# Two-block transformer: attention with convolution, gated feed-forward, attention with pooling, squared-ReLU feed-forward

A Trainium2 kernel in Tile, and a series of changes to it. Each change is traced through the code, then its result is given.

The kernel runs two transformer blocks over 256 tokens, the first with 16 extra meta tokens. `load_unit` streams weight blocks through `nc.sync` and splits each into a high and a low part, and in most groups `ws_group` or `ws1_group` multiplies those parts with split activations into four PSUM banks from `bank()`. Side work such as norms, softmax heads, convolution norms and pooling is written as generators in two `lanes`; each `tick()` after a weight unit advances the front generator of each lane by one step, going on to the next one in the same tick if it ends, and `drain()` runs them to their end. Large activations share the `act` tag with 14 slots, and small rows share `sm`. The framework derives semaphores from the tracked reads and writes of each tile in code order, so a read waits only for writes that the code places before it.

## The inputs

The reference program's inputs, by name, type and shape:

~~~text
x: float32 [1, 256, 2048]
meta: float32 [16, 2048]
norm_mix: float32 [1, 2048]
w_in: float32 [1, 2048, 6152]
b_f: float32 [1, 8]
conv_w: float32 [1, 3, 1024]
out_gain: float32 [1, 2048]
w_out: float32 [1, 2048, 2048]
norm_ffn: float32 [1, 2048]
w_gate: float32 [1, 2048, 5632]
w_up: float32 [1, 2048, 5632]
w_down: float32 [1, 5632, 2048]
final_norm: float32 [2048]
positions_2: int32 [1, 256]
w_in_2: float32 [1, 2048, 8192]
w_pool_2: float32 [1, 4, 256, 256]
pool_scale_2: float32 [1, 1024]
w_branch_attn_2: float32 [1, 1024, 2048]
w_branch_pool_2: float32 [1, 1024, 2048]
w_out_2: float32 [1, 2048, 2048]
ln_mix_g_2: float32 [1, 2048]
ln_mix_b_2: float32 [1, 2048]
w_ff1_2: float32 [1, 2048, 8192]
w_ff2_2: float32 [1, 8192, 2048]
ln_ff_g_2: float32 [1, 2048]
ln_ff_b_2: float32 [1, 2048]
~~~

## The kernel

This version passes the check below.

~~~python
import numpy as np
from contextlib import ExitStack
import concourse.bass as bass
import concourse.tile as tile
from concourse import mybir
from concourse._compat import with_exitstack
F32 = mybir.dt.float32
F32R = mybir.dt.float32r
I32 = mybir.dt.int32
AF = mybir.ActivationFunctionType
OP = mybir.AluOpType
AX = mybir.AxisListType
PSUM = bass.MemoryType.PSUM
P = 128
D = 2048
KD = D // P
SEQ = 256
META = 16
T1 = SEQ + META
H = 8
DFF = 5632
DFF2 = 8192
EPS = 1e-6
LN_EPS = 1e-5
NEG = -1e30
SCALE = 128.0 ** -0.5
ALPHA = 2.0 ** 0.25
WINDOWS = (2, 4, 8, 16)
TWO_PI = 2.0 * np.pi
C_NMIX, C_CONV, C_GAIN, C_NFFN, C_NFIN, C_PSC, C_LNG, C_LNB, C_BF, N_PAR = (
    0, 16, 40, 56, 72, 88, 96, 112, 128, 129)
K_ID, K_ONE, K_FRQ, K_SGN, N_CST = 0, 128, 256, 257, 258
M_1, M_2, M_CNT, N_1, N_2, N_MSK = 0, 416, 800, 416, 768, 1184
def _split_2pi():
    parts, rest = [], TWO_PI
    for _ in range(2):
        e = np.floor(np.log2(rest))
        unit = 2.0 ** (e - 11)
        c = np.floor(rest / unit) * unit
        parts.append(float(c))
        rest -= c
    parts.append(float(np.float32(rest)))
    return parts
@with_exitstack
def block_kernel(ctx: ExitStack, tc: tile.TileContext, xT, params, cst, invc, msk, positions,
                 w_in, w_out, w_gate, w_up, w_down, w_in2, w_pool, w_ba, w_bp, w_out2,
                 w_ff1, w_ff2, ln_g, ln_b, out):
    nc = tc.nc
    UK = 2
    wraw = ctx.enter_context(tc.tile_pool(name="wraw", bufs=4))
    whi = ctx.enter_context(tc.tile_pool(name="whi", bufs=4))
    wlo = ctx.enter_context(tc.tile_pool(name="wlo", bufs=4))
    cp = ctx.enter_context(tc.tile_pool(name="cp", bufs=1))
    act = ctx.enter_context(tc.tile_pool(name="act", bufs=14))
    sm = ctx.enter_context(tc.tile_pool(name="sm", bufs=15))
    ev = ctx.enter_context(tc.tile_pool(name="ev", bufs=6))
    tiny = ctx.enter_context(tc.tile_pool(name="tiny", bufs=8))
    psm = ctx.enter_context(tc.tile_pool(name="psm", bufs=6, space=PSUM))
    pss = ctx.enter_context(tc.tile_pool(name="pss", bufs=2, space=PSUM))
    uid = [0]
    def nm(s):
        uid[0] += 1
        return f"{s}_{uid[0]}"
    def big(shape, dt=F32, s="big"):
        return act.tile(shape, dt, tag="act", name=nm(s))
    def small(n=SEQ, s="sm", dt=F32, p=P):
        return sm.tile([p, n], dt, tag="sm", name=nm(s))
    def evac(n=SEQ, s="ev"):
        return ev.tile([P, n], F32, tag="ev", name=nm(s))
    def bank(s="pm"):
        return psm.tile([P, 512], F32, tag="pm", name=nm(s))
    def side(s="ps"):
        return pss.tile([P, 512], F32, tag="ps", name=nm(s))
    mm = nc.tensor.matmul
    END = object()
    V, S, G = nc.vector, nc.scalar, nc.gpsimd
    def tables(name, after=None):
        if after is None:
            return S.preload_act_table_set(name)
        with tc.issue_after(after.ins):
            return S.preload_act_table_set(name)
    loaded = tables("natural_log_exp_and_others")
    lanes = ([], [])
    newest = [None]
    def product(*a, **k):
        newest[0] = mm(*a, **k)
    def tick():
        for lane in lanes:
            while lane:
                with tc.issue_after(newest[0].ins):
                    if next(lane[0], END) is not END:
                        break
                    lane.pop(0)
    def drain():
        while any(lanes):
            tick()
    def load_unit(w, k0, nk, c0, n=512, apart=False):
        r = wraw.tile([P, nk, n], F32, tag="wr", name=nm("wr"))
        h = whi.tile([P, nk, n], F32R, tag="wh", name=nm("wh"))
        lo = wlo.tile([P, nk, n], F32R, tag="wl", name=nm("wl"))
        src = w[k0 * P:(k0 + nk) * P, c0:c0 + n].rearrange("(k p) f -> p k f", p=P)
        for k in ([slice(i, i + 1) for i in range(nk)] if apart else [slice(0, nk)]):
            nc.sync.dma_start(r[:, k], src[:, k])
            S.copy(h[:, k], r[:, k])
            V.tensor_sub(lo[:, k], r[:, k], h[:, k].bitcast(F32))
        return h, lo
    def ws_group(w, c0, xs, K, stagger=0):
        ps = [bank() for _ in range(4)]
        def products(f, k0, wh, wl):
            for kk in range(UK):
                k = k0 + kk
                x = xs[k // 4][:, k % 4]
                s = slice(f * P, (f + 1) * P)
                product(ps[f], wh[:, kk, s], x.rearrange("p a t -> p (a t)"), start=(k == 0), stop=False)
                product(ps[f][:, :SEQ], wl[:, kk, s], x[:, 0], start=False, stop=(k == K - 1))
        end = []
        for k0 in range(0, K, UK):
            wh, wl = load_unit(w, k0, UK, c0)
            if k0 >= K - stagger * UK:
                end.append((k0, wh, wl))
                continue
            for f in range(4):
                products(f, k0, wh, wl)
            tick()
        for f in range(4 if end else 0):
            for unit in end:
                products(f, *unit)
        return ps
    def fold(ps):
        t = evac(s="fb")
        S.copy(t, ps[:, SEQ:])
        V.tensor_add(t, ps[:, :SEQ], t)
        return t
    def split_to(dst, src, n=None):
        S.copy(dst[:, 0], src)
        V.tensor_sub(dst[:, 1], src, dst[:, 0].bitcast(F32))
    def split_scaled(dst, src, g):
        S.activation(dst[:, 0], src, AF.Copy, scale=g)
        V.scalar_tensor_tensor(dst[:, 1], src, g, dst[:, 0].bitcast(F32), op0=OP.mult, op1=OP.subtract)
    def newton_rsqrt(dst, v, n, p=P):
        r = small(n, "rr", p=p)
        with tc.issue_after(loaded.ins):
            S.activation(r, v, AF.Ln)
        last = S.activation(r, r, AF.Exp, scale=-0.5)
        a = small(n, "ra", p=p)
        V.scalar_tensor_tensor(a, r, -0.5, r, op0=OP.mult, op1=OP.mult)
        V.tensor_mul(a, a, v)
        V.scalar_tensor_tensor(dst, a, 1.5, r, op0=OP.add, op1=OP.mult)
        return last
    def rsqrt(dst, src, mul, eps, n, p=P):
        v = small(n, "rv", p=p)
        V.tensor_scalar(v, src, mul, eps, op0=OP.mult, op1=OP.add)
        return newton_rsqrt(dst, v, n, p)
    par = cp.tile([P, N_PAR], F32, name="par")
    cs = cp.tile([P, N_CST], F32, name="cs")
    mk = cp.tile([P, N_2], F32, name="mk")
    ident = cs[:, K_ID:K_ID + P]
    ones = cs[:, K_ONE:K_ONE + P]
    xs1 = []
    sums1 = []
    made1 = []
    xr0 = big([P, 4, T1], s="xr")
    def fetch_x(xr, c, k, n):
        src = xT[(4 * c + k) * P:(4 * c + k + n) * P, :].rearrange("(k p) t -> p k t", p=P)
        nc.sync.dma_start(xr[:, k:k + n], src)
    def load_x(c):
        if c == 0:
            xr = xr0
            fetch_x(xr, c, 2, 2)
        else:
            xr = big([P, 4, T1], s="xr")
            fetch_x(xr, c, 0, 4)
        xc = big([P, 4, 2, T1], F32R, s="xs")
        for k in range(4):
            split_scaled(xc[:, k], xr[:, k], par[:, C_NMIX + 4 * c + k:C_NMIX + 4 * c + k + 1])
        xs1.append(xc)
        sq = big([P, 4, T1], s="sq")
        made = G.tensor_mul(sq, xr, xr)
        made1.append(made)
        if c == 0:
            sums1.append(sq)
            with tc.issue_after(made.ins):
                nc.gpsimd.dma_start(cs, cst)
                nc.gpsimd.dma_start(mk[:, :N_1], msk[:, M_1:M_1 + N_1])
        else:
            G.tensor_add(sums1[0], sums1[0], sq)
    nc.sync.dma_start(par, params)
    fetch_x(xr0, 0, 0, 2)
    rs1 = cp.tile([P, T1], F32, name="rs1")
    acc = cp.tile([P, SEQ], F32, name="acc")
    rope = cp.tile([P, 2, 2, SEQ], F32, name="rope")
    def norm1():
        yield
        for h in (2, 1):
            G.tensor_add(sums1[0][:, :h], sums1[0][:, :h], sums1[0][:, h:2 * h])
        yield
        yield
        pq = side()
        mm(pq[:, :T1], ones, sums1[0][:, 0], start=True, stop=True)
        last1.append(rsqrt(rs1, pq[:, :T1], 1.0 / D, EPS, T1))
    last1 = []
    def ws1_group(c0, t0, first=False):
        n = T1 - t0
        ps = [bank() for _ in range(4)]
        for k0 in range(0, KD, UK):
            wh, wl = load_unit(w_in, k0, UK, c0, apart=first and k0 == 0)
            if first and k0 // UK in (0, 2, 3):
                load_x(len(xs1))
            if first and k0 == 0:
                load_x(1)
            for f in range(4):
                for kk in range(UK):
                    k = k0 + kk
                    s = slice(f * P, (f + 1) * P)
                    xh, xl = xs1[k // 4][:, k % 4, 0, t0:], xs1[k // 4][:, k % 4, 1, t0:]
                    product(ps[f][:, :n], wh[:, kk, s], xh, start=(k == 0), stop=False)
                    product(ps[f][:, :n], wh[:, kk, s], xl, start=False, stop=False)
                    product(ps[f][:, :n], wl[:, kk, s], xh, start=False, stop=(k == KD - 1))
            if first and k0 == 12:
                lanes[0].append(norm1())
            tick()
        return ps
    q1 = big([P, H, SEQ], s="q1")
    k1 = big([P, H, T1], s="k1")
    def scale_q():
        for h in range(H):
            V.tensor_mul(q1[:, h], q1[:, h], rs1[:, META:])
            if h % 2:
                yield
    for g in range(2):
        for f, ps in enumerate(ws1_group(g * 512, META, first=(g == 0))):
            S.activation(q1[:, g * 4 + f], ps[:, :SEQ], AF.Copy, scale=SCALE)
    drain()
    lanes[1].append(scale_q())
    loaded = tables("trig_and_small", last1[0])
    pi = small(SEQ, "pi", I32)
    nc.gpsimd.dma_start(pi, bass.AP(tensor=positions.tensor, offset=positions.offset, ap=[[0, P], [1, SEQ]]))
    ang = small(s="ang")
    V.tensor_copy(ang, pi)
    V.tensor_scalar_mul(ang, ang, cs[:, K_FRQ:K_FRQ + 1])
    MAGIC = 1.5 * 2.0 ** 23
    kk_ = small(s="kk")
    V.tensor_scalar(kk_, ang, float(np.float32(1.0 / TWO_PI)), MAGIC, op0=OP.mult, op1=OP.add)
    V.tensor_scalar_add(kk_, kk_, -MAGIC)
    kh = small(s="kh")
    V.tensor_scalar(kh, kk_, 1.0 / 2048, MAGIC, op0=OP.mult, op1=OP.add)
    V.tensor_scalar(kh, kh, -MAGIC, 2048.0, op0=OP.add, op1=OP.mult)
    V.tensor_sub(kk_, kk_, kh)
    for c in _split_2pi():
        for part in (kh, kk_):
            V.scalar_tensor_tensor(ang, part, -c, ang, op0=OP.mult, op1=OP.add)
    lim = float(np.nextafter(np.float32(np.pi), np.float32(0)))
    V.tensor_scalar(ang, ang, lim, -lim, op0=OP.min, op1=OP.max)
    cos, sin = rope[:, 0, 0], rope[:, 0, 1]
    S.activation(cos, ang, AF.Abs)
    V.tensor_scalar(cos, cos, -1.0, float(np.float32(np.pi / 2)), op0=OP.mult, op1=OP.add)
    with tc.issue_after(loaded.ins):
        S.activation(sin, ang, AF.Sin)
        last = S.activation(cos, cos, AF.Sin)
    loaded = tables("natural_log_exp_and_others", last)
    V.tensor_scalar_mul(sin, sin, cs[:, K_SGN:K_SGN + 1])
    for g in range(2):
        for f, ps in enumerate(ws1_group(1024 + g * 512, 0)):
            V.tensor_mul(k1[:, g * 4 + f], ps[:, :T1], rs1)
    wfr = tiny.tile([P, KD, H], F32, tag="wfr", name="wfr", bufs=1)
    with tc.issue_after(made1[0].ins):
        nc.gpsimd.dma_start(wfr, w_in[:, 6144:6152].rearrange("(k p) f -> p k f", p=P))
    wf = big([P, KD, P], F32R, s="wf")
    G.memset(wf.bitcast(F32), 0.0)
    cr = []
    sel = big([H, H, P], F32R, s="sel")
    v1m = cp.tile([META, H, P], F32, name="v1m")
    cq = cp.tile([P, 2, H], F32, name="cq")
    def forget():
        S.copy(wf[:, :, 0:H], wfr)
        V.tensor_sub(wf[:, :, 32:32 + H], wfr, wf[:, :, 0:H].bitcast(F32))
        S.copy(sel, ident[0:H, 0:H].unsqueeze(2).to_broadcast([H, H, P]))
        yield
        pf = side()
        for k in range(KD):
            for a in range(2):
                mm(pf[:, :T1], wf[:, k], xs1[k // 4][:, k % 4, a], start=(k == 0 and a == 0),
                   stop=(k == KD - 1 and a == 1))
        yield
        f0 = small(T1, "f0", p=H)
        S.copy(f0, pf[32:32 + H, :T1])
        f1 = small(T1, "f1", p=H)
        V.tensor_add(f1, pf[0:H, :T1], f0)
        V.tensor_mul(f1, f1, rs1[0:H])
        V.tensor_scalar_add(f1, f1, par[0:H, C_BF:C_BF + 1])
        fe = small(T1, "fe", p=H)
        S.activation(fe, f1, AF.Abs)
        S.activation(fe, fe, AF.Exp, scale=-1.0)
        fz = small(T1, "fz", p=H)
        V.tensor_scalar_add(fz, fe, 2.0)
        V.reciprocal(fz, fz)
        V.tensor_mul(fz, fz, fe)
        fz2 = small(T1, "fz2", p=H)
        V.tensor_mul(fz2, fz, fz)
        fp = small(T1, "fp", p=H)
        V.tensor_scalar_mul(fp, fz2, 1.0 / 17)
        for n in (15, 13, 11, 9, 7, 5, 3):
            V.scalar_tensor_tensor(fp, fp, 1.0 / n, fz2, op0=OP.add, op1=OP.mult)
        V.scalar_tensor_tensor(fp, fp, 1.0, fz, op0=OP.add, op1=OP.mult)
        V.tensor_scalar_mul(fp, fp, 2.0)
        lf = small(T1, "lf", p=H)
        V.scalar_tensor_tensor(lf, f1, 0.0, fp, op0=OP.min, op1=OP.subtract)
        cc = small(T1, "cc", p=H)
        one8 = small(T1, "one8", p=H)
        V.memset(one8, 1.0)
        V.tensor_tensor_scan(cc, one8, lf, 0.0, op0=OP.mult, op1=OP.add)
        cr.extend(small(T1, "cr", F32R, p=H) for _ in range(2))
        S.activation(cr[0], cc, AF.Copy, scale=-1.0)
        V.scalar_tensor_tensor(cr[1], cc, -1.0, cr[0].bitcast(F32), op0=OP.mult, op1=OP.subtract)
        for _ in range(8):
            yield
        for i in range(2):
            pt = side()
            nc.tensor.transpose(pt[:, :H], cc[:, META + i * P:META + (i + 1) * P], ident[0:H, 0:H])
            V.tensor_copy(cq[:, i], pt[:, :H])
    lanes[0].append(forget())
    v1 = big([P, 2, H, P], s="v1")
    def turn_v(h, vT):
        yield
        pt = side()
        nc.tensor.transpose(pt[:, 0:P], vT[:, META:META + P], ident)
        nc.tensor.transpose(pt[:, P:2 * P], vT[:, META + P:], ident)
        nc.tensor.transpose(pt[:META, 2 * P:3 * P], vT[:, 0:META], ident)
        S.copy(v1[:, :, h], pt[:, :2 * P].rearrange("p (a d) -> p a d", a=2))
        V.tensor_copy(v1m[:, h], pt[:META, 2 * P:3 * P])
    for g in range(2):
        for f, ps in enumerate(ws1_group(2048 + g * 512, 0)):
            vT = evac(T1, "vT")
            V.tensor_mul(vT, ps[:, :T1], rs1)
            lanes[1].append(turn_v(g * 4 + f, vT))
    ys = [big([P, 4, 2, SEQ], F32R, s="ys") for _ in range(4)]
    def group_norm(o, sq, gi):
        pg = side()
        mm(pg[:, :SEQ], ones, sq, start=True, stop=True)
        r = small(s="grs")
        rsqrt(r, pg[:, :SEQ], 1.0 / P, EPS, SEQ)
        V.scalar_tensor_tensor(o, o, par[:, C_GAIN + gi:C_GAIN + gi + 1], r, op0=OP.mult, op1=OP.mult)
        split_to(ys[gi // 4][:, gi % 4], o)
    def heads1():
        for h in range(H):
            ps_ = []
            for i in range(2):
                n = META + (i + 1) * P
                s = side()
                mm(s[:, :n], q1[:, h, i * P:(i + 1) * P], k1[:, h, :n], start=True, stop=False)
                for a in range(2):
                    mm(s[:, :n], sel[:, h], cr[a][:, :n], start=False, stop=(a == 1))
                p = small(T1, "p")[:, :n]
                m0 = M_1 + i * 144
                V.scalar_tensor_tensor(p, s[:, :n], cq[:, i, h:h + 1], mk[:, m0:m0 + n],
                                       op0=OP.add, op1=OP.add)
                mx = tiny.tile([P, 1], F32, tag="t1", name=nm("mx"))
                V.tensor_reduce(mx, p, axis=AX.X, op=OP.max, negate=True)
                l = tiny.tile([P, 1], F32, tag="t1", name=nm("l"))
                S.activation(p, p, AF.Exp, bias=mx, accum_out=l)
                V.reciprocal(l, l)
                V.tensor_scalar_mul(p, p, l)
                ps_.append(p)
            yield
            yield
            turned = []
            for i in range(2):
                p = ps_[i]
                pt = side()
                for j in range(i + 1):
                    nc.tensor.transpose(pt[:, j * P:(j + 1) * P], p[:, META + j * P:META + (j + 1) * P], ident)
                nc.tensor.transpose(pt[:META, 2 * P:3 * P], p[:, :META], ident)
                t = small(SEQ, "pT")
                S.copy(t[:, :(i + 1) * P], pt[:, :(i + 1) * P])
                tm = small(P, "pTm")
                V.tensor_copy(tm[:META], pt[:META, 2 * P:3 * P])
                turned.append((t, tm))
            yield
            po = side()
            for i in range(2):
                t, tm = turned[i]
                o = po[:, i * P:(i + 1) * P]
                for j in range(i + 1):
                    mm(o, v1[:, j, h], t[:, j * P:(j + 1) * P], start=(j == 0), stop=False)
                mm(o, v1m[:, h], tm[:META], start=False, stop=True)
            o = small(s="o1")
            S.copy(o, po[:, :SEQ])
            sq = small(s="sq1")
            S.activation(sq, po[:, :SEQ], AF.Square)
            yield
            group_norm(o, sq, h)
            yield
    lanes[0].append(heads1())
    def conv_norm(o, sq, gi):
        group_norm(o, sq, gi)
        yield
    T2 = SEQ + 2
    for g in range(2):
        gu = big([P, 2, 4, T2], s="gu")
        gc, u = gu[:, 0], gu[:, 1]
        for f, ps in enumerate(ws1_group(4096 + g * 512, META - 2)):
            V.tensor_mul(gc[:, f], ps[:, :T2], rs1[:, META - 2:])
        for f, ps in enumerate(ws1_group(5120 + g * 512, META - 2)):
            V.tensor_mul(u[:, f], ps[:, :T2], rs1[:, META - 2:])
            V.tensor_mul(u[:, f], u[:, f], gc[:, f])
        cv = gc[:, :, :SEQ]
        for f in range(4):
            w = [par[:, C_CONV + j * 8 + g * 4 + f:C_CONV + j * 8 + g * 4 + f + 1] for j in range(3)]
            S.activation(cv[:, f], u[:, f, 0:SEQ], AF.Copy, scale=w[0])
            V.scalar_tensor_tensor(cv[:, f], u[:, f, 1:SEQ + 1], w[1], cv[:, f], op0=OP.mult, op1=OP.add)
            V.scalar_tensor_tensor(cv[:, f], u[:, f, 2:SEQ + 2], w[2], cv[:, f], op0=OP.mult, op1=OP.add)
            V.tensor_mul(cv[:, f], cv[:, f], rs1[:, META:])
        for f, ps in enumerate(ws1_group(3072 + g * 512, META)):
            o = small(s="oc")
            V.tensor_mul(o, ps[:, :SEQ], cv[:, f])
            sq = small(s="sqc")
            S.activation(sq, o, AF.Square)
            lanes[1].append(conv_norm(o, sq, H + g * 4 + f))
    def sum_sq(acc, v, j):
        if j == 0:
            S.activation(acc, v, AF.Square)
        else:
            t = evac(s="sq")
            S.activation(t, v, AF.Square)
            V.tensor_add(acc, acc, t)
    def ones_sum(acc):
        p = side()
        mm(p[:, :SEQ], ones, acc, start=True, stop=True)
        return p[:, :SEQ]
    hres = [big([P, 8, SEQ], s="hres") for _ in range(2)]
    hs = []
    nc.gpsimd.dma_start(mk, msk[:, M_2:M_2 + N_2])
    for g in range(4):
        xr = big([P, 4, SEQ], s="xres")
        nc.sync.dma_start(xr, xT[g * 512:(g + 1) * 512, META:].rearrange("(k p) t -> p k t", p=P))
        hc = big([P, 4, 2, SEQ], F32R, s="hs")
        hs.append(hc)
        for f, ps in enumerate(ws_group(w_out, g * 512, ys, KD, stagger=3 * (g == 3))):
            j = g * 4 + f
            t = evac(s="wo")
            V.tensor_add(t, ps[:, SEQ:], xr[:, f])
            hv = hres[j // 8][:, j % 8]
            V.tensor_add(hv, ps[:, :SEQ], t)
            split_scaled(hc[:, f], hv, par[:, C_NFFN + j:C_NFFN + j + 1])
            sum_sq(acc, hv, j)
    rs2 = rs1[:, :SEQ]
    def norm2():
        yield
        yield
        rsqrt(rs2, ones_sum(acc), 1.0 / D, EPS, SEQ)
    lanes[1].append(norm2())
    x2s = []
    for part, (g0, g1) in enumerate(((0, 6), (6, 11))):
        hid = []
        for g in range(g0, g1):
            gt = big([P, 4, SEQ], s="gt")
            for f, ps in enumerate(ws_group(w_gate, g * 512, hs, KD)):
                t = fold(ps)
                V.tensor_mul(t, t, rs2)
                silu = S.activation(gt[:, f], t, AF.Silu)
            hc = big([P, 4, 2, SEQ], F32R, s="hid")
            hid.append(hc)
            for f, ps in enumerate(ws_group(w_up, g * 512, hs, KD)):
                t = fold(ps)
                V.tensor_mul(t, t, rs2)
                V.tensor_mul(t, t, gt[:, f])
                split_to(hc[:, f], t)
        wd = w_down[g0 * 512:g1 * 512]
        for g in range(4):
            if part == 1:
                xc = big([P, 4, 2, SEQ], F32R, s="x2s")
                x2s.append(xc)
            for f, ps in enumerate(ws_group(wd, g * 512, hid, 4 * (g1 - g0),
                                                 stagger=3 * (part == 1 and g == 3))):
                j = g * 4 + f
                hv = hres[j // 8][:, j % 8]
                t = evac(s="wd")
                V.tensor_add(t, ps[:, SEQ:], hv)
                V.tensor_add(hv, ps[:, :SEQ], t)
                if part == 1:
                    split_scaled(xc[:, f], hv, par[:, C_NFIN + j:C_NFIN + j + 1])
                    sum_sq(acc, hv, j)
    loaded = tables("natural_log_exp_and_others", silu)
    rs3 = cp.tile([P, SEQ], F32, name="rs3")
    rs3a = cp.tile([P, SEQ], F32, name="rs3a")
    rs3t = cp.tile([P, 2], F32, name="rs3t")
    def norm3():
        yield
        yield
        rsqrt(rs3, ones_sum(acc), 1.0 / D, EPS, SEQ)
        yield
        V.tensor_scalar_mul(rs3a, rs3, ALPHA)
        pr = side()
        for i in range(2):
            mm(pr[:, i:i + 1], acc[:, i * P:(i + 1) * P], ones[:, 0:1], start=True, stop=True)
        rsqrt(rs3t, pr[:, 0:2], 1.0 / D, EPS, 2)
        yield
        for a in range(2):
            V.tensor_mul(rope[:, 1, a], rope[:, 0, a], rs3)
        yield
        for a in range(2):
            V.tensor_scalar_mul(rope[:, 0, a], rope[:, 1, a], SCALE)
    lanes[1].append(norm3())
    yp = [big([P, 4, 2, SEQ], F32R, s="yp") for _ in range(2)]
    pr_ = big([P, 4, 2, 256], s="pr")
    nc.sync.dma_start(pr_, w_pool.rearrange("g (k p) f -> p g k f", p=P))
    ph = big([P, 4, 2, 256], F32R, s="ph")
    S.copy(ph, pr_)
    plo = big([P, 4, 2, 256], F32R, s="plo")
    V.tensor_sub(plo, pr_, ph.bitcast(F32))
    def pool(pg, u):
        run = u
        shift_ = 1
        while shift_ < WINDOWS[pg]:
            nx = big([P, 2, SEQ], s="run")
            S.copy(nx[:, :, :shift_], run[:, :, :shift_])
            V.tensor_add(nx[:, :, shift_:], run[:, :, shift_:], run[:, :, :SEQ - shift_])
            run = nx
            shift_ *= 2
        iv = small(s="iv")
        nc.gpsimd.dma_start(iv, bass.AP(tensor=invc.tensor, offset=invc.offset + pg * SEQ, ap=[[0, P], [1, SEQ]]))
        yield
        pl = big([P, 2, 2, SEQ], F32R, s="pl")
        for a in range(2):
            t = small(s="plt")
            V.tensor_mul(t, run[:, a], iv)
            V.tensor_sub(t, t, u[:, a])
            split_to(pl[:, a], t)
        yield
        yield
        yield
        for o in range(2):
            ps2 = side()
            s = slice(o * P, (o + 1) * P)
            for a in range(2):
                mm(ps2, ph[:, pg, a, s], pl[:, a].rearrange("p a t -> p (a t)"), start=(a == 0), stop=False)
                mm(ps2[:, :SEQ], plo[:, pg, a, s], pl[:, a, 0], start=False, stop=(a == 1))
            j = pg * 2 + o
            t = fold(ps2)
            split_scaled(yp[j // 4][:, j % 4], t, par[:, C_PSC + j:C_PSC + j + 1])
    for g in range(2):
        for f, ps in enumerate(ws_group(w_in2, 3072 + g * 512, x2s, KD)):
            if f % 2 == 0:
                u = big([P, 2, SEQ], s="u2")
            t = fold(ps)
            V.tensor_mul(u[:, f % 2], t, rs3)
            if f % 2:
                lanes[0].append(pool(g * 2 + f // 2, u))
    oa = [big([P, 4, 2, SEQ], F32R, s="oa") for _ in range(2)]
    def rotary(dst, ps, a):
        t = fold(ps)
        sw = small(s="sw")
        S.copy(sw[0:64], t[64:128])
        S.copy(sw[64:128], t[0:64])
        V.tensor_mul(dst, t, rope[:, a, 0])
        V.tensor_mul(sw, sw, rope[:, a, 1])
        V.tensor_add(dst, dst, sw)
    heads_last = [None]
    def heads2(g, q, k, v):
        for f in range(4):
            ps_ = []
            for i in range(2):
                n = (i + 1) * P
                m0 = i * P
                s = side()
                mm(s[:, :n], q[:, f, i * P:(i + 1) * P], k[:, f, :n], start=True, stop=True)
                s2 = small(s="s2")
                V.tensor_add(s2[:, :n], s[:, :n], mk[:, m0:m0 + n])
                mx = tiny.tile([P, 1], F32, tag="t1", name=nm("mx"))
                V.tensor_reduce(mx, s2[:, :n], axis=AX.X, op=OP.max, negate=True)
                p = small(s="p2")
                with tc.issue_after(loaded.ins):
                    heads_last[0] = S.activation(p[:, :n], s2[:, :n], AF.Exp, bias=mx)
                l = tiny.tile([P, 1], F32, tag="t1", name=nm("l"))
                V.scalar_tensor_tensor(p[:, :n], p[:, :n], 1.0, mk[:, M_CNT - M_2 + m0:M_CNT - M_2 + m0 + n],
                                       op0=OP.mult, op1=OP.mult, accum_out=l)
                V.reciprocal(l, l)
                V.tensor_scalar_mul(p[:, :n], p[:, :n], l)
                ps_.append(p)
            yield
            yield
            pt = side()
            nc.tensor.transpose(pt[:, 0:P], ps_[0][:, 0:P], ident)
            nc.tensor.transpose(pt[:, P:2 * P], ps_[1][:, 0:P], ident)
            nc.tensor.transpose(pt[:, 2 * P:3 * P], ps_[1][:, P:2 * P], ident)
            t0 = small(s="pT0")
            S.copy(t0, pt[:, :2 * P])
            t1 = small(P, "pT1")
            V.tensor_copy(t1, pt[:, 2 * P:3 * P])
            yield
            po = side()
            mm(po[:, :SEQ], v[:, 0, f], t0, start=True, stop=False)
            mm(po[:, P:SEQ], v[:, 1, f], t1, start=False, stop=True)
            d = oa[g][:, f]
            S.copy(d[:, 0], po[:, :SEQ])
            V.tensor_sub(d[:, 1], po[:, :SEQ], d[:, 0].bitcast(F32))
            yield
    for g in range(2):
        qk = big([P, 2, 4, SEQ], s="qk2")
        q, k = qk[:, 0], qk[:, 1]
        v = big([P, 2, 4, P], s="v2")
        for f, ps in enumerate(ws_group(w_in2, g * 512, x2s, KD)):
            rotary(q[:, f], ps, 0)
        for f, ps in enumerate(ws_group(w_in2, 1024 + g * 512, x2s, KD)):
            rotary(k[:, f], ps, 1)
        pv = [bank() for _ in range(2)]
        for k0 in range(0, KD, UK):
            wh, wl = load_unit(w_in2, k0, UK, 2048 + g * 512)
            for kk in range(UK):
                kq = k0 + kk
                for i in range(2):
                    x = x2s[kq // 4][:, kq % 4, :, i * P:(i + 1) * P]
                    product(pv[i], x[:, 0], wh[:, kk], start=(kq == 0), stop=False)
                    product(pv[i], x[:, 0], wl[:, kk], start=False, stop=False)
                    product(pv[i], x[:, 1], wh[:, kk], start=False, stop=(kq == KD - 1))
            tick()
        for i in range(2):
            S.activation(v[:, i].rearrange("p h d -> p (h d)"), pv[i], AF.Copy, scale=rs3t[:, i:i + 1])
        lanes[0].append(heads2(g, q, k, v))
    def residual():
        for j in range(KD):
            hv = hres[j // 8][:, j % 8]
            V.scalar_tensor_tensor(hv, hv, par[:, C_NFIN + j:C_NFIN + j + 1], rs3a,
                                   op0=OP.mult, op1=OP.mult)
            if j % 2:
                yield
    lanes[1].append(residual())
    gates = []
    for g in range(8):
        if g % 2 == 0:
            gt = big([P, 2, 4, SEQ], s="gates")
            gates.append(gt)
        for f, ps in enumerate(ws_group(w_in2, 4096 + g * 512, x2s, KD)):
            t = fold(ps)
            V.tensor_mul(gt[:, g % 2, f], t, rs3)
    drain()
    with tc.issue_after(heads_last[0].ins):
        for gt in gates:
            last = S.activation(gt, gt, AF.Sigmoid)
    loaded = tables("natural_log_exp_and_others", last)
    ms = []
    for g in range(4):
        mc = big([P, 4, 2, SEQ], F32R, s="ms")
        ms.append(mc)
        ma = big([P, 4, SEQ], s="ma")
        ga = gates[g // 2][:, g % 2]
        gp = gates[2 + g // 2][:, g % 2]
        for f, ps in enumerate(ws_group(w_ba, g * 512, oa, 8)):
            t = fold(ps)
            V.tensor_mul(ma[:, f], t, ga[:, f])
        for f, ps in enumerate(ws_group(w_bp, g * 512, yp, 8)):
            t = fold(ps)
            V.tensor_mul(t, t, gp[:, f])
            V.tensor_add(t, t, ma[:, f])
            split_to(mc[:, f], t)
    acc_m = acc
    acc_1, acc_2, m0, d = (rope[:, a // 2, a % 2] for a in range(4))
    def sums(j, hv):
        if j == 0:
            S.copy(acc_1, hv)
            S.activation(acc_2, hv, AF.Square)
            V.tensor_scalar_add(acc_2, acc_2, LN_EPS * D / P)
            return
        t = evac(s="sq")
        S.activation(t, hv, AF.Square)
        if j < KD - 2:
            V.tensor_add(acc_1, acc_1, hv)
            V.tensor_add(acc_2, acc_2, t)
            return
        for p, v, a in ((p_1, hv, acc_1), (p_2, t, acc_2)):
            if j == KD - 2:
                mm(p[:, :SEQ], ones, a, start=True, stop=False)
            mm(p[:, :SEQ], ones, v, start=False, stop=(j == KD - 1))
    def shift():
        S.activation(m0, ones_sum(acc_m), AF.Copy, scale=1.0 / (8 * P))
        yield
        for j in list(range(8, KD)) + list(range(8)):
            hv = hres[j // 8][:, j % 8]
            V.tensor_sub(hv, hv, m0)
            if j < 8:
                sums(j, hv)
            if j % 4 == 3 or j in (1, 5):
                yield
    p_1 = p_2 = None
    for g in range(4):
        if g == 3:
            p_1, p_2 = side(), side()
        for f, ps in enumerate(ws_group(w_out2, g * 512, ms, KD, stagger=3 * (g == 3))):
            j = g * 4 + f
            hv = hres[j // 8][:, j % 8]
            t = evac(s="w2")
            V.tensor_add(t, ps[:, SEQ:], hv)
            V.tensor_add(hv, ps[:, :SEQ], t)
            if j == 0:
                V.tensor_copy(acc_m, hv)
            elif j < 8:
                V.tensor_add(acc_m, acc_m, hv)
            if j == 7:
                lanes[0].append(shift())
            elif j > 7:
                sums(j, hv)
        if g == 2:
            drain()
    S.activation(d, p_1[:, :SEQ], AF.Copy, scale=1.0 / D)
    d2 = small(s="d2")
    S.activation(d2, p_1[:, :SEQ], AF.Square, scale=1.0 / D)
    var = small(s="var")
    V.scalar_tensor_tensor(var, p_2[:, :SEQ], 1.0 / D, d2, op0=OP.mult, op1=OP.subtract)
    rs4 = rs1[:, :SEQ]
    newton_rsqrt(rs4, var, SEQ)
    x3s = [big([P, 4, 2, SEQ], F32R, s="x3s") for _ in range(4)]
    for j in range(KD):
        hv = hres[j // 8][:, j % 8]
        gj, bj = par[:, C_LNG + j:C_LNG + j + 1], par[:, C_LNB + j:C_LNB + j + 1]
        x = x3s[j // 4][:, j % 4]
        (V if j < 3 else G).tensor_sub(hv, hv, d)
        V.scalar_tensor_tensor(hv, hv, gj, rs4, op0=OP.mult, op1=OP.mult)
        S.activation(x[:, 0], hv, AF.Identity, bias=bj)
        V.scalar_tensor_tensor(x[:, 1], hv, bj, x[:, 0].bitcast(F32), op0=OP.add, op1=OP.subtract)
    res = [big([P, 4, 512], s="res") for _ in range(2)]
    lng = lnb = None
    stats = [cp.tile([P, 4, 6], F32, name=f"st{i}") for i in range(2)]
    def finish(i):
        mv = tiny.tile([P, 2], F32, tag="mv", name=nm("mv"))
        V.bn_aggr(mv, stats[i].rearrange("p a b -> p (a b)"))
        r = tiny.tile([P, 1], F32, tag="t1", name=nm("r"))
        rsqrt(r, mv[:, 1:2], 1.0, LN_EPS, 1)
        b = tiny.tile([P, 1], F32, tag="t1", name=nm("b"))
        V.scalar_tensor_tensor(b, mv[:, 0:1], -1.0, r, op0=OP.mult, op1=OP.mult)
        for g in (3, 2, 0, 1):
            y = res[i][:, g]
            s = slice(g * 512, (g + 1) * 512)
            if g == 3 or (g == 2 and i == 0):
                S.activation(y, y, AF.Identity, scale=r, bias=b)
                G.tensor_mul(y, y, lng[:, s])
                G.tensor_add(y, y, lnb[:, s])
            else:
                V.scalar_tensor_tensor(y, y, mv[:, 0:1], lng[:, s], op0=OP.subtract, op1=OP.mult)
                V.scalar_tensor_tensor(y, y, r, lnb[:, s], op0=OP.mult, op1=OP.add)
            (S if g >= 2 else nc.sync).dma_start(out[i * P:(i + 1) * P, s], y)
    for part in range(2):
        hid = []
        for g in range(part * 8, part * 8 + 8):
            hc = big([P, 4, 2, SEQ], F32R, s="hid2")
            hid.append(hc)
            for f, ps in enumerate(ws_group(w_ff1, g * 512, x3s, KD)):
                t = fold(ps)
                V.scalar_tensor_tensor(t, t, 0.0, t, op0=OP.max, op1=OP.mult)
                split_to(hc[:, f], t)
            if part == 0 and g < 4:
                for j in range(g * 4, g * 4 + 4):
                    hv = hres[j // 8][:, j % 8]
                    S.activation(hv, hv, AF.Identity, bias=par[:, C_LNB + j:C_LNB + j + 1])
                for i in range(2):
                    pt = side()
                    for f in range(4):
                        j = g * 4 + f
                        nc.tensor.transpose(pt[:, f * P:(f + 1) * P],
                                            hres[j // 8][:, j % 8, i * P:(i + 1) * P], ident)
                    S.activation(res[i][:, g], pt, AF.Copy, scale=ALPHA)
        if part == 1:
            lng = big([P, D], s="lng")
            nc.gpsimd.dma_start(lng, bass.AP(tensor=ln_g.tensor, offset=ln_g.offset, ap=[[0, P], [1, D]]))
            lnb = big([P, D], s="lnb")
            nc.gpsimd.dma_start(lnb, bass.AP(tensor=ln_b.tensor, offset=ln_b.offset, ap=[[0, P], [1, D]]))
        for g in range(4):
            po = [bank() for _ in range(2)]
            end = []
            def products(i, k0, wh, wl):
                for kk in range(UK):
                    k = k0 + kk
                    x = hid[k // 4][:, k % 4, :, i * P:(i + 1) * P]
                    product(po[i], x[:, 0], wh[:, kk], start=(k == 0), stop=False)
                    product(po[i], x[:, 0], wl[:, kk], start=False, stop=False)
                    product(po[i], x[:, 1], wh[:, kk], start=False, stop=(k == 31))
            for k0 in range(0, 32, UK):
                wh, wl = load_unit(w_ff2, part * 32 + k0, UK, g * 512)
                if part == 1 and g == 3 and k0 >= 32 - 4 * UK:
                    end.append((k0, wh, wl))
                    continue
                for i in range(2):
                    products(i, k0, wh, wl)
            for i in range(2):
                for unit in end:
                    products(i, *unit)
                V.tensor_add(res[i][:, g], po[i], res[i][:, g])
                if part == 1:
                    V.bn_stats(stats[i][:, g], res[i][:, g])
                    if g == 3:
                        finish(i)
def _constants():
    c = np.zeros((P, N_CST), np.float32)
    c[:, K_ID:K_ID + P] = np.eye(P)
    c[:, K_ONE:K_ONE + P] = 1.0
    row = np.arange(P)[:, None]
    m = np.zeros((P, N_MSK), np.float32)
    for i in range(2):
        n = META + (i + 1) * P
        o = M_1 + i * 144
        m[:, o:o + n] = np.where(np.arange(n)[None] <= META + i * P + row, 0.0, NEG)
        n = (i + 1) * P
        dist = i * P + row - np.arange(n)[None]
        cnt = np.zeros(dist.shape)
        for window, dil in ((128, 1), (512, 4), (2048, 16)):
            cnt += (dist >= 0) & (dist % dil == 0) & (dist <= window)
        m[:, M_2 + i * P:M_2 + i * P + n] = np.where(cnt > 0, 0.0, NEG)
        m[:, M_CNT + i * P:M_CNT + i * P + n] = cnt
    half = np.arange(P) % 64
    c[:, K_FRQ] = (10000.0 ** (-half.astype(np.float64) / 64)).astype(np.float32)
    c[:, K_SGN] = np.where(np.arange(P) < 64, -1.0, 1.0)
    t = np.arange(1, SEQ + 1)
    invc = np.stack([(1.0 / np.minimum(t, w)).astype(np.float32) for w in WINDOWS])
    return c, m, invc
def kernel(**inputs):
    import concourse.bacc as _bacc
    from concourse.bass_utils import run_bass_kernel_spmd as _run
    a = {n: np.asarray(v) for n, v in inputs.items()}
    def cols(v):
        return v.reshape(-1, P).T
    params = np.zeros((P, N_PAR), np.float32)
    params[:, C_NMIX:C_NMIX + 16] = cols(a["norm_mix"][0])
    for j in range(3):
        params[:, C_CONV + 8 * j:C_CONV + 8 * j + 8] = cols(a["conv_w"][0, j])
    params[:, C_GAIN:C_GAIN + 16] = cols(a["out_gain"][0])
    params[:, C_NFFN:C_NFFN + 16] = cols(a["norm_ffn"][0])
    params[:, C_NFIN:C_NFIN + 16] = cols(a["final_norm"])
    params[:, C_PSC:C_PSC + 8] = cols(a["pool_scale_2"][0])
    params[:, C_LNG:C_LNG + 16] = cols(a["ln_mix_g_2"][0])
    params[:, C_LNB:C_LNB + 16] = cols(a["ln_mix_b_2"][0])
    params[:H, C_BF] = a["b_f"][0]
    cst, msk, invc = _constants()
    arrays = {
        "xT": np.concatenate([a["meta"], a["x"][0]], axis=0).T,
        "params": params, "cst": cst, "invc": invc, "msk": msk,
        "positions": a["positions_2"],
        "w_in": a["w_in"][0], "w_out": a["w_out"][0], "w_gate": a["w_gate"][0],
        "w_up": a["w_up"][0], "w_down": a["w_down"][0], "w_in2": a["w_in_2"][0],
        "w_pool": a["w_pool_2"][0], "w_ba": a["w_branch_attn_2"][0],
        "w_bp": a["w_branch_pool_2"][0], "w_out2": a["w_out_2"][0],
        "w_ff1": a["w_ff1_2"][0], "w_ff2": a["w_ff2_2"][0],
        "ln_g": a["ln_ff_g_2"], "ln_b": a["ln_ff_b_2"],
    }
    arrays = {f"in_{n}": np.ascontiguousarray(v) for n, v in arrays.items()}
    nc = _bacc.Bacc("TRN2", target_bir_lowering=False, num_devices=1)
    args = [nc.dram_tensor(n, v.shape, mybir.dt.from_np(v.dtype), kind="ExternalInput").ap()
            for n, v in arrays.items()]
    args.append(nc.dram_tensor("out_0", (SEQ, D), F32, kind="ExternalOutput").ap())
    with tile.TileContext(nc) as tc:
        block_kernel(tc, *args)
    r = _run(nc, [arrays], core_ids=[0])
    return np.asarray(r.results[0]["out_0"]).reshape(1, SEQ, D)
~~~

## The check

Each version is built for the chip and then run in the instruction-level simulator with its race detector on. The run must end, and the outputs must be finite and agree with the reference within bounds. A version can fail by a data race (a PSUM bank conflict among them), a semaphore race, a deadlock, NaN or inf, wrong values, a read of memory that it has not written, or a refusal by the build. The simulator fills memory that was never written with NaN and refuses most reads of bytes that still belong to an earlier tile. Tile gives a tile its slot at its first write; tiles of one tag take their slots in the order in which the code first writes them, while other ready work may be reordered; a deadlock over slots is found when the kernel is built.

## Change 1, to the kernel above

~~~diff
--- before.py
+++ after.py
@@ -663,14 +663,13 @@
             return
         t = evac(s="sq")
         S.activation(t, hv, AF.Square)
-        if j < KD - 2:
+        if j < KD - 1:
             V.tensor_add(acc_1, acc_1, hv)
             V.tensor_add(acc_2, acc_2, t)
-            return
-        for p, v, a in ((p_1, hv, acc_1), (p_2, t, acc_2)):
-            if j == KD - 2:
+        else:
+            for p, v, a in ((p_1, hv, acc_1), (p_2, t, acc_2)):
                 mm(p[:, :SEQ], ones, a, start=True, stop=False)
-            mm(p[:, :SEQ], ones, v, start=False, stop=(j == KD - 1))
+                mm(p[:, :SEQ], ones, v, start=False, stop=True)
     def shift():
         S.activation(m0, ones_sum(acc_m), AF.Copy, scale=1.0 / (8 * P))
         yield
@@ -727,17 +726,17 @@
         rsqrt(r, mv[:, 1:2], 1.0, LN_EPS, 1)
         b = tiny.tile([P, 1], F32, tag="t1", name=nm("b"))
         V.scalar_tensor_tensor(b, mv[:, 0:1], -1.0, r, op0=OP.mult, op1=OP.mult)
-        for g in (3, 2, 0, 1):
+        for g in (3, 0, 1, 2):
             y = res[i][:, g]
             s = slice(g * 512, (g + 1) * 512)
-            if g == 3 or (g == 2 and i == 0):
+            if g == 3:
                 S.activation(y, y, AF.Identity, scale=r, bias=b)
                 G.tensor_mul(y, y, lng[:, s])
                 G.tensor_add(y, y, lnb[:, s])
             else:
                 V.scalar_tensor_tensor(y, y, mv[:, 0:1], lng[:, s], op0=OP.subtract, op1=OP.mult)
                 V.scalar_tensor_tensor(y, y, r, lnb[:, s], op0=OP.mult, op1=OP.add)
-            (S if g >= 2 else nc.sync).dma_start(out[i * P:(i + 1) * P, s], y)
+            (S if g == 3 else nc.sync).dma_start(out[i * P:(i + 1) * P, s], y)
     for part in range(2):
         hid = []
         for g in range(part * 8, part * 8 + 8):
~~~

The change lets sums add into acc_1 and acc_2 up to the second-to-last tile, leaving one pair of matmuls each for p_1 and p_2, and reorders the slices in finish with only slice 3 on ScalarE. Two things are to be checked: whether p_1 and p_2 count each of the KD tiles exactly once, and whether every slice of res is fully normalized before its DMA to out.

`shift` sits alone in its lane and gets eight ticks in group g = 2. Its fourth tick calls `sums` for j = 0, where `S.copy(acc_1, hv)` and a square start the sums, and its seventh reaches j = 7. The evacuation after those ticks adds j = 8 to 11, and group 3 adds 12 to 14 under `if j < KD - 1:`. At j = 15 the `start=True` matmul brings in tiles 0 to 14 and the next brings in tile 15: 15 + 1 = 16 = `KD`.

`p_1` and `p_2` are 2 KiB per partition, one bank each, and `drain()` after g = 2 leaves both `pss` slots to them. The Trainium skill's PSUM page states that an opening matmul clears accumulate bits in its own bank, so opening `p_2` leaves `p_1` intact.

`for g in (3, 0, 1, 2):` visits each slice once. Slice 3 gets `scale=r, bias=b`, then `lng` and `lnb`; slices 0 to 2 get the same expression in two vector instructions. Every branch writes `y` before the `dma_start` line reads it, and that tracked dependency holds the transfer on either queue.

Verdict: it passes the check.

Result: the version passed the check.

## Change 2, to the kernel above

~~~diff
--- before.py
+++ after.py
@@ -185,7 +185,7 @@
         else:
             G.tensor_add(sums1[0], sums1[0], sq)
     nc.sync.dma_start(par, params)
-    fetch_x(xr0, 0, 0, 2)
+    load_x(0)
     rs1 = cp.tile([P, T1], F32, name="rs1")
     acc = cp.tile([P, SEQ], F32, name="acc")
     rope = cp.tile([P, 2, 2, SEQ], F32, name="rope")
@@ -206,8 +206,6 @@
             wh, wl = load_unit(w_in, k0, UK, c0, apart=first and k0 == 0)
             if first and k0 // UK in (0, 2, 3):
                 load_x(len(xs1))
-            if first and k0 == 0:
-                load_x(1)
             for f in range(4):
                 for kk in range(UK):
                     k = k0 + kk
~~~

The change replaces the early fetch_x call on xr0 with load_x(0) and drops the extra load_x(1) from the first pass of ws1_group. Two things are to be checked: whether every chunk of xs1 is appended before the products that index it, and whether all four chunks of xr0 are written before split_scaled and G.tensor_mul read them.

With `load_x(0)` called ahead of `ws1_group`, `xs1` has length 1 at the first pass. The condition `k0 // UK in (0, 2, 3)` fires at k0 = 0, 4 and 6, and `load_x(len(xs1))` appends chunks 1, 2 and 3 there. The products index `xs1[k // 4]`, so chunk 1 is first needed at k0 = 4, chunk 2 at 8 and chunk 3 at 12. Every index exists when it is used.

`fetch_x(xr, c, k, n)` fills `xr[:, k:k + n]`. For c = 0 `load_x` binds `xr = xr0` and calls `fetch_x(xr, c, 2, 2)`, which fills chunks 2 and 3. Chunks 0 and 1 belonged to the replaced line `fetch_x(xr0, 0, 0, 2)`; the calls for c = 1 to 3 fill tiles of their own.

The loop over `split_scaled` starts at k = 0, and its `S.activation(dst[:, 0], src, AF.Copy, scale=g)` reads `xr[:, 0]`, 272 columns without a writer. There is no write for the dependency tracking to wait on, so the read meets memory never written. On a chip, stale SBUF bytes would enter `xs1` and the norm.

Verdict: it reads memory that it has not written, or goes out of bounds.

Result: the version read memory that it had not written, or went out of bounds.

~~~text
RuntimeError: Attempt to read data for sbuf tensor xr_1_89 (id: 9) accessed memory that's uninitialized
~~~

## Change 3, to the kernel above

~~~diff
--- before.py
+++ after.py
@@ -51,7 +51,7 @@
     whi = ctx.enter_context(tc.tile_pool(name="whi", bufs=4))
     wlo = ctx.enter_context(tc.tile_pool(name="wlo", bufs=4))
     cp = ctx.enter_context(tc.tile_pool(name="cp", bufs=1))
-    act = ctx.enter_context(tc.tile_pool(name="act", bufs=14))
+    act = ctx.enter_context(tc.tile_pool(name="act", bufs=13))
     sm = ctx.enter_context(tc.tile_pool(name="sm", bufs=15))
     ev = ctx.enter_context(tc.tile_pool(name="ev", bufs=6))
     tiny = ctx.enter_context(tc.tile_pool(name="tiny", bufs=8))
@@ -727,7 +727,7 @@
         rsqrt(r, mv[:, 1:2], 1.0, LN_EPS, 1)
         b = tiny.tile([P, 1], F32, tag="t1", name=nm("b"))
         V.scalar_tensor_tensor(b, mv[:, 0:1], -1.0, r, op0=OP.mult, op1=OP.mult)
-        for g in (3, 2, 0, 1):
+        for g in ((0, 1, 3, 2), (3, 2, 0, 1))[i]:
             y = res[i][:, g]
             s = slice(g * 512, (g + 1) * 512)
             if g == 3 or (g == 2 and i == 0):
@@ -737,7 +737,7 @@
             else:
                 V.scalar_tensor_tensor(y, y, mv[:, 0:1], lng[:, s], op0=OP.subtract, op1=OP.mult)
                 V.scalar_tensor_tensor(y, y, r, lnb[:, s], op0=OP.mult, op1=OP.add)
-            (S if g >= 2 else nc.sync).dma_start(out[i * P:(i + 1) * P, s], y)
+            (S if g == 3 and i else nc.sync).dma_start(out[i * P:(i + 1) * P, s], y)
     for part in range(2):
         hid = []
         for g in range(part * 8, part * 8 + 8):
~~~

The change cuts the act pool from 14 buffers to 13, gives finish a separate slice order for each row half, and moves most output DMAs to the sync queue. Two things are to be checked: whether 13 slots hold all act tiles that must be live together, including x3s, res and hid, and whether finish completes each slice of res before its DMA reads it.

In part 0 the `hres` tiles are last read by the transposes of g = 0 to 3, so their two slots come free. Three sets remain: four `x3s`, which part 1 reads again in `ws_group(w_ff1, g * 512, x3s, KD)`; two `res`, which accumulate until `finish`; and eight `hid2`. That is 4 + 2 + 8 = 14 against 13 slots. Seven `hid2` fill the pool, and `S.copy(dst[:, 0], src)` for the eighth waits.

A slot could come from an older `hid2`, but each is read by all four `w_ff2` groups. In group 0 the units k0 = 28 and 30 need `hid[7]`, so they keep two of the four `whi` slots; the same units of group 1 keep the other two. Group 2's first unit then gets no slot, the older `hid2` keep readers, and `x3s` waits on weights queued still later. The circle closes on `hid[7]`.

In `finish` both orders, `(0, 1, 3, 2)` and `(3, 2, 0, 1)`, visit four slices once, and each `dma_start` follows the writes of `y` in code. That place holds, but the build stops at the slots.

Verdict: it deadlocks.

Result: the version deadlocked.

~~~text
DeadlockException: Deadlock detected!
Tile hid2_3120_18569 (needed by I-18754, InstTensorCopy from kernel.py::135) is waiting for a slot of tag 'act' of pool 'act' (bufs=13); all of that tag's slots are held by hid2_2881_17070, hid2_2916_17291, hid2_2951_17512, hid2_2986_17733, hid2_3021_17954, hid2_3054_18159, hid2_3087_18364, res_2879_17066, res_2880_17067, x3s_2875_16998, x3s_2876_16999, x3s_2877_17000, x3s_2878_17001.
Tile wh_3256_19361 (needed by I-19364, InstTensorCopy from kernel.py::104) is waiting for a slot of tag 'wh' of pool 'whi' (bufs=4); all of that tag's slots are held by wh_3198_19029, wh_3201_19047, wh_3248_19321, wh_3251_19339.
[cut]
~~~

## Change 4, on top of change 1

~~~diff
--- before.py
+++ after.py
@@ -55,8 +55,8 @@
     sm = ctx.enter_context(tc.tile_pool(name="sm", bufs=15))
     ev = ctx.enter_context(tc.tile_pool(name="ev", bufs=6))
     tiny = ctx.enter_context(tc.tile_pool(name="tiny", bufs=8))
-    psm = ctx.enter_context(tc.tile_pool(name="psm", bufs=6, space=PSUM))
-    pss = ctx.enter_context(tc.tile_pool(name="pss", bufs=2, space=PSUM))
+    psm = ctx.enter_context(tc.tile_pool(name="psm", bufs=5, space=PSUM))
+    pss = ctx.enter_context(tc.tile_pool(name="pss", bufs=3, space=PSUM))
     uid = [0]
     def nm(s):
         uid[0] += 1
@@ -159,17 +159,12 @@
     xs1 = []
     sums1 = []
     made1 = []
-    xr0 = big([P, 4, T1], s="xr")
-    def fetch_x(xr, c, k, n):
-        src = xT[(4 * c + k) * P:(4 * c + k + n) * P, :].rearrange("(k p) t -> p k t", p=P)
-        nc.sync.dma_start(xr[:, k:k + n], src)
     def load_x(c):
-        if c == 0:
-            xr = xr0
-            fetch_x(xr, c, 2, 2)
-        else:
-            xr = big([P, 4, T1], s="xr")
-            fetch_x(xr, c, 0, 4)
+        xr = big([P, 4, T1], s="xr")
+        for k in range(0, 4, 2 if c == 0 else 4):
+            n = 2 if c == 0 else 4
+            src = xT[(4 * c + k) * P:(4 * c + k + n) * P, :].rearrange("(k p) t -> p k t", p=P)
+            nc.sync.dma_start(xr[:, k:k + n], src)
         xc = big([P, 4, 2, T1], F32R, s="xs")
         for k in range(4):
             split_scaled(xc[:, k], xr[:, k], par[:, C_NMIX + 4 * c + k:C_NMIX + 4 * c + k + 1])
@@ -185,7 +180,7 @@
         else:
             G.tensor_add(sums1[0], sums1[0], sq)
     nc.sync.dma_start(par, params)
-    fetch_x(xr0, 0, 0, 2)
+    load_x(0)
     rs1 = cp.tile([P, T1], F32, name="rs1")
     acc = cp.tile([P, SEQ], F32, name="acc")
     rope = cp.tile([P, 2, 2, SEQ], F32, name="rope")
@@ -206,8 +201,6 @@
             wh, wl = load_unit(w_in, k0, UK, c0, apart=first and k0 == 0)
             if first and k0 // UK in (0, 2, 3):
                 load_x(len(xs1))
-            if first and k0 == 0:
-                load_x(1)
             for f in range(4):
                 for kk in range(UK):
                     k = k0 + kk
@@ -222,16 +215,11 @@
         return ps
     q1 = big([P, H, SEQ], s="q1")
     k1 = big([P, H, T1], s="k1")
-    def scale_q():
-        for h in range(H):
-            V.tensor_mul(q1[:, h], q1[:, h], rs1[:, META:])
-            if h % 2:
-                yield
     for g in range(2):
         for f, ps in enumerate(ws1_group(g * 512, META, first=(g == 0))):
-            S.activation(q1[:, g * 4 + f], ps[:, :SEQ], AF.Copy, scale=SCALE)
+            V.scalar_tensor_tensor(q1[:, g * 4 + f], ps[:, :SEQ], SCALE, rs1[:, META:],
+                                   op0=OP.mult, op1=OP.mult)
     drain()
-    lanes[1].append(scale_q())
     loaded = tables("trig_and_small", last1[0])
     pi = small(SEQ, "pi", I32)
     nc.gpsimd.dma_start(pi, bass.AP(tensor=positions.tensor, offset=positions.offset, ap=[[0, P], [1, SEQ]]))
@@ -312,7 +300,7 @@
         cr.extend(small(T1, "cr", F32R, p=H) for _ in range(2))
         S.activation(cr[0], cc, AF.Copy, scale=-1.0)
         V.scalar_tensor_tensor(cr[1], cc, -1.0, cr[0].bitcast(F32), op0=OP.mult, op1=OP.subtract)
-        for _ in range(8):
+        for _ in range(4):
             yield
         for i in range(2):
             pt = side()
@@ -391,9 +379,11 @@
             group_norm(o, sq, h)
             yield
     lanes[0].append(heads1())
-    def conv_norm(o, sq, gi):
+    def conv_norm(o, gi):
+        sq = small(s="sqc")
+        S.activation(sq, o, AF.Square)
+        yield
         group_norm(o, sq, gi)
-        yield
     T2 = SEQ + 2
     for g in range(2):
         gu = big([P, 2, 4, T2], s="gu")
@@ -413,9 +403,7 @@
         for f, ps in enumerate(ws1_group(3072 + g * 512, META)):
             o = small(s="oc")
             V.tensor_mul(o, ps[:, :SEQ], cv[:, f])
-            sq = small(s="sqc")
-            S.activation(sq, o, AF.Square)
-            lanes[1].append(conv_norm(o, sq, H + g * 4 + f))
+            lanes[1].append(conv_norm(o, H + g * 4 + f))
     def sum_sq(acc, v, j):
         if j == 0:
             S.activation(acc, v, AF.Square)
@@ -445,7 +433,6 @@
             sum_sq(acc, hv, j)
     rs2 = rs1[:, :SEQ]
     def norm2():
-        yield
         yield
         rsqrt(rs2, ones_sum(acc), 1.0 / D, EPS, SEQ)
     lanes[1].append(norm2())
@@ -486,7 +473,6 @@
     rs3t = cp.tile([P, 2], F32, name="rs3t")
     def norm3():
         yield
-        yield
         rsqrt(rs3, ones_sum(acc), 1.0 / D, EPS, SEQ)
         yield
         V.tensor_scalar_mul(rs3a, rs3, ALPHA)
@@ -526,7 +512,6 @@
             V.tensor_mul(t, run[:, a], iv)
             V.tensor_sub(t, t, u[:, a])
             split_to(pl[:, a], t)
-        yield
         yield
         yield
         for o in range(2):
~~~

The change moves one PSUM bank from psm to pss, merges the first x fetches into load_x, scales q1 by rs1 at evacuation, squares inside conv_norm, and trims yields. Two things are to be checked: whether five psm and three pss slots serve every bank and side tile without a deadlock, and whether rs1 is written before each q1 evacuation reads it.

Each `[P, 512]` F32 tile is 2 KiB per partition, one bank, and 5 + 3 = 8 banks are what PSUM has. A weight group opens four `bank()` tiles and its evacuations read them, four within five. Each lane fills and reads one `side()` tile before taking another, so two lanes hold two; `p_1` and `p_2` are held together only after `drain()` has emptied both lanes. Three slots suffice.

`rs1` is first written by `rsqrt(rs1, ...)` in `norm1`, behind three `yield` lines. `norm1` is appended at k0 = 12 of the first group, whose remaining ticks, at k0 = 12 and 14, carry it to the second `yield`. The group then returns, and `V.scalar_tensor_tensor(q1[:, g * 4 + f], ps[:, :SEQ], SCALE, rs1[:, META:],` is traced for f = 0 to 3. The third and fourth steps of `norm1` come with the ticks at k0 = 0 and 2 of group 1, so the write follows four reads in code.

Dependency tracking orders a read only behind earlier writes. Those four evacuations read columns 16 to 271 of `rs1` while nothing has been written there, and a chip would scale heads 0 to 3 by stale bytes.

Verdict: it reads memory that it has not written, or goes out of bounds.

Result: the version read memory that it had not written, or went out of bounds.

~~~text
RuntimeError: Attempt to read data for sbuf tensor rs1_106 (id: 12) accessed memory that's uninitialized
~~~
